# Score issue order on the tensor engine in the differential-attention groups

A Trainium2 kernel in raw Bass, reviewed for correctness before it was run.

## The reference

~~~python
import math
import jax
import jax.numpy as jnp
from jax import lax
import numpy as np
D_MODEL = 1024
BATCH = 1
SEQ = 1024
DEPTH = 2
CTX_LEN = 256
GRID_W = 64
N_MIXERS = 2
NA_HEADS = 16
NA_HEAD_DIM = D_MODEL // NA_HEADS
NA_WIN_ROWS = 8
NA_WIN_COLS = 16
DIFF_HEADS = 8
DIFF_HEAD_DIM = D_MODEL // (2 * DIFF_HEADS)
ROPE_THETA = 10000.0
Q_BLOCK = 128
N_EXPERTS = 16
N_GROUPS = 4
EXPERTS_PER_GROUP = N_EXPERTS // N_GROUPS
TOP_K = 2
D_EXPERT = 1024
N_MOD = 6
NORM_EPS = 1e-6
N_NA_LAYERS = (DEPTH + 1) // 2
N_DIFF_LAYERS = DEPTH // 2
kernel_name = "hybrid_natten_diffattn_grouped_moe_dit"
def rms_norm(x, g):
    xf = x.astype(jnp.float32)
    y = xf * lax.rsqrt(jnp.mean(xf * xf, axis=-1, keepdims=True) + NORM_EPS)
    return (y * g.astype(jnp.float32)).astype(x.dtype)
def modulate(h, shift, scale):
    return h * (1 + scale) + shift
def to_heads(t, n_heads, head_dim):
    b, n, _ = t.shape
    return t.reshape(b, n, n_heads, head_dim).transpose(0, 2, 1, 3)
def from_heads(t):
    b, h, n, d = t.shape
    return t.transpose(0, 2, 1, 3).reshape(b, n, h * d)
def axial_rope(n_tokens, head_dim):
    t = jnp.arange(n_tokens)
    row = (t // GRID_W).astype(jnp.float32)
    col = (t % GRID_W).astype(jnp.float32)
    n_freq = head_dim // 4
    inv_freq = ROPE_THETA ** (-jnp.arange(n_freq, dtype=jnp.float32) / n_freq)
    ang = jnp.concatenate([row[:, None] * inv_freq, col[:, None] * inv_freq], axis=-1)
    return jnp.cos(ang), jnp.sin(ang)
def apply_rope(x, cos, sin):
    cos = cos.astype(x.dtype)
    sin = sin.astype(x.dtype)
    x1, x2 = jnp.split(x, 2, axis=-1)
    return jnp.concatenate([x1 * cos - x2 * sin, x1 * sin + x2 * cos], axis=-1)
def dense_attention(q, k, v, scale):
    s = jnp.einsum("bhqd,bhkd->bhqk", q, k).astype(jnp.float32) * scale
    p = jax.nn.softmax(s, axis=-1).astype(v.dtype)
    return jnp.einsum("bhqk,bhkd->bhqd", p, v)
def neighbourhood_attention(hl, hc, w_qkv, w_o, rpb, ctx_out):
    b, s, _ = hl.shape
    rows = s // GRID_W
    wr = min(NA_WIN_ROWS, rows)
    n_band = wr * GRID_W
    scale = NA_HEAD_DIM ** -0.5
    ql, kl, vl = [to_heads(t, NA_HEADS, NA_HEAD_DIM) for t in jnp.split(hl @ w_qkv, 3, axis=-1)]
    qc, kc, vc = [to_heads(t, NA_HEADS, NA_HEAD_DIM) for t in jnp.split(hc @ w_qkv, 3, axis=-1)]
    kl_rows = kl.reshape(b, NA_HEADS, rows, GRID_W, NA_HEAD_DIM)
    vl_rows = vl.reshape(b, NA_HEADS, rows, GRID_W, NA_HEAD_DIM)
    q_blocks = ql.reshape(b, NA_HEADS, rows, GRID_W, NA_HEAD_DIM).transpose(2, 0, 1, 3, 4)
    row_ids = jnp.arange(rows)
    row_start = jnp.clip(row_ids - wr // 2, 0, rows - wr)
    col = jnp.arange(GRID_W)
    col_start = jnp.clip(col - NA_WIN_COLS // 2, 0, GRID_W - NA_WIN_COLS)
    in_window = (col[None, :] >= col_start[:, None]) & (col[None, :] < col_start[:, None] + NA_WIN_COLS)
    band_mask = jnp.broadcast_to(in_window[:, None, :], (GRID_W, wr, GRID_W)).reshape(GRID_W, n_band)
    n_dc = 2 * NA_WIN_COLS - 1
    dc_idx = jnp.clip(col[None, :] - col[:, None] + NA_WIN_COLS - 1, 0, n_dc - 1)
    rpb_flat = rpb.reshape(NA_HEADS, -1)
    def row_block(args):
        q, r, r0 = args
        k = lax.dynamic_slice_in_dim(kl_rows, r0, wr, axis=2).reshape(b, NA_HEADS, n_band, NA_HEAD_DIM)
        v = lax.dynamic_slice_in_dim(vl_rows, r0, wr, axis=2).reshape(b, NA_HEADS, n_band, NA_HEAD_DIM)
        dr_idx = r0 + jnp.arange(wr) - r + NA_WIN_ROWS - 1
        bias_idx = (dr_idx[None, :, None] * n_dc + dc_idx[:, None, :]).reshape(GRID_W, n_band)
        bias = rpb_flat[:, bias_idx].astype(jnp.float32)
        s_nb = jnp.einsum("bhqd,bhkd->bhqk", q, k).astype(jnp.float32) * scale + bias
        s_nb = jnp.where(band_mask, s_nb, -jnp.inf)
        s_ctx = jnp.einsum("bhqd,bhkd->bhqk", q, kc).astype(jnp.float32) * scale
        p = jax.nn.softmax(jnp.concatenate([s_nb, s_ctx], axis=-1), axis=-1).astype(v.dtype)
        return (jnp.einsum("bhqk,bhkd->bhqd", p[..., :n_band], v)
                + jnp.einsum("bhqk,bhkd->bhqd", p[..., n_band:], vc))
    o = lax.map(row_block, (q_blocks, row_ids, row_start))
    o = o.transpose(1, 2, 0, 3, 4).reshape(b, NA_HEADS, s, NA_HEAD_DIM)
    yl = from_heads(o) @ w_o
    yc = from_heads(dense_attention(qc, kc, vc, scale)) @ w_o if ctx_out else None
    return yl, yc
def diff_lambda_init(layer_idx):
    return 0.8 - 0.6 * math.exp(-0.3 * (layer_idx - 1))
def diff_attention(hl, hc, w_qkv, w_o, lam, subln_g, lam_init, cos, sin, ctx_out):
    b, s, _ = hl.shape
    scale = DIFF_HEAD_DIM ** -0.5
    def project(h):
        n = h.shape[1]
        q, k, v = jnp.split(h @ w_qkv, 3, axis=-1)
        q = q.reshape(b, n, DIFF_HEADS, 2, DIFF_HEAD_DIM).transpose(0, 2, 3, 1, 4)
        k = k.reshape(b, n, DIFF_HEADS, 2, DIFF_HEAD_DIM).transpose(0, 2, 3, 1, 4)
        v = to_heads(v, DIFF_HEADS, 2 * DIFF_HEAD_DIM)
        return q, k, v
    ql, kl, vl = project(hl)
    qc, kc, vc = project(hc)
    ql = apply_rope(ql, cos, sin)
    kl = apply_rope(kl, cos, sin)
    lam_f = lam.astype(jnp.float32)
    lam_full = jnp.exp(jnp.sum(lam_f[0] * lam_f[1])) - jnp.exp(jnp.sum(lam_f[2] * lam_f[3])) + lam_init
    def diff_map(q, k, v):
        sc = jnp.einsum("bhiqd,bhikd->bhiqk", q, k).astype(jnp.float32) * scale
        p = jax.nn.softmax(sc, axis=-1)
        a = (p[:, :, 0] - lam_full * p[:, :, 1]).astype(v.dtype)
        return jnp.einsum("bhqk,bhkd->bhqd", a, v)
    k_all = jnp.concatenate([kl, kc], axis=3)
    v_all = jnp.concatenate([vl, vc], axis=2)
    nb = s // Q_BLOCK
    q_blocks = ql.reshape(b, DIFF_HEADS, 2, nb, Q_BLOCK, DIFF_HEAD_DIM).transpose(3, 0, 1, 2, 4, 5)
    o = lax.map(lambda q: diff_map(q, k_all, v_all), q_blocks)
    o = o.transpose(1, 2, 0, 3, 4).reshape(b, DIFF_HEADS, s, 2 * DIFF_HEAD_DIM)
    def finish(t):
        return from_heads(rms_norm(t, subln_g) * (1 - lam_init)) @ w_o
    yl = finish(o)
    yc = finish(diff_map(qc, kc, vc)) if ctx_out else None
    return yl, yc
def grouped_moe(h, router_w, router_b, w_gate, w_up, w_down):
    t = h.shape[0]
    scores = jax.nn.sigmoid((h @ router_w).astype(jnp.float32))
    sel = (scores + router_b.astype(jnp.float32)).reshape(t, N_GROUPS, EXPERTS_PER_GROUP)
    group_score = jnp.sum(lax.top_k(sel, 2)[0], axis=-1)
    group = jnp.argmax(group_score, axis=-1)
    sel_in = jnp.take_along_axis(sel, group[:, None, None], axis=1)[:, 0]
    _, local = lax.top_k(sel_in, TOP_K)
    expert = group[:, None] * EXPERTS_PER_GROUP + local
    gate = jnp.take_along_axis(scores, expert, axis=-1)
    gate = gate / jnp.sum(gate, axis=-1, keepdims=True)
    flat_e = expert.reshape(-1)
    order = jnp.argsort(flat_e)
    tok = order // TOP_K
    sizes = jnp.bincount(flat_e, length=N_EXPERTS).astype(jnp.int32)
    xs = h[tok]
    a = lax.ragged_dot(xs, w_gate, sizes)
    u = lax.ragged_dot(xs, w_up, sizes)
    y = lax.ragged_dot(jax.nn.silu(a) * u, w_down, sizes)
    y = y * gate.reshape(-1)[order][:, None].astype(y.dtype)
    return jnp.zeros_like(h).at[tok].add(y.astype(h.dtype))
def setup_inputs(seed: int = 0) -> dict:
    key = jax.random.key(seed)
    ks = jax.random.split(key, 19)
    d = D_MODEL
    inv = d ** -0.5
    def normal(k, shape, std):
        return jax.random.normal(k, shape, jnp.float32) * std
    return {
        "x": normal(ks[0], (BATCH, SEQ, d), 1.0),
        "c": normal(ks[1], (BATCH, d), 1.0),
        "ctx": normal(ks[2], (BATCH, CTX_LEN, d), 1.0),
        "c_ctx": normal(ks[3], (d,), 1.0),
        "mod_w": normal(ks[4], (DEPTH, d, N_MOD * d), 0.5 * inv),
        "mod_b": normal(ks[5], (DEPTH, N_MOD * d), 0.02),
        "norm_mix": 1.0 + normal(ks[6], (DEPTH, d), 0.02),
        "norm_ffn": 1.0 + normal(ks[7], (DEPTH, d), 0.02),
        "w_qkv": normal(ks[8], (DEPTH, d, 3 * d), inv),
        "w_o": normal(ks[9], (DEPTH, d, d), inv),
        "na_rpb": normal(ks[10], (N_NA_LAYERS, NA_HEADS, 2 * NA_WIN_ROWS - 1, 2 * NA_WIN_COLS - 1), 0.1),
        "diff_lambda": normal(ks[11], (N_DIFF_LAYERS, 4, DIFF_HEAD_DIM), 0.1),
        "diff_subln": 1.0 + normal(ks[12], (N_DIFF_LAYERS, 2 * DIFF_HEAD_DIM), 0.02),
        "router_w": normal(ks[13], (d, N_EXPERTS), inv),
        "router_b": normal(ks[14], (N_EXPERTS,), 0.01),
        "expert_w_gate": normal(ks[15], (DEPTH, N_EXPERTS, d, D_EXPERT), inv),
        "expert_w_up": normal(ks[16], (DEPTH, N_EXPERTS, d, D_EXPERT), inv),
        "expert_w_down": normal(ks[17], (DEPTH, N_EXPERTS, D_EXPERT, d), D_EXPERT ** -0.5),
        "final_norm": 1.0 + normal(ks[18], (d,), 0.02),
    }
def reference(x, c, ctx, c_ctx, mod_w, mod_b, norm_mix, norm_ffn, w_qkv, w_o, na_rpb, diff_lambda,
              diff_subln, router_w, router_b, expert_w_gate, expert_w_up, expert_w_down, final_norm):
    b, s, d_model = x.shape
    cos, sin = axial_rope(s, DIFF_HEAD_DIM)
    c_act = jax.nn.silu(c)
    c_ctx_act = jax.nn.silu(c_ctx)
    xl, xc = x, ctx
    for i in range(DEPTH):
        last = i == DEPTH - 1
        mod_l = jnp.split((c_act @ mod_w[i] + mod_b[i])[:, None, :], N_MOD, axis=-1)
        mod_c = jnp.split((c_ctx_act @ mod_w[i] + mod_b[i])[None, None, :], N_MOD, axis=-1)
        hl = modulate(rms_norm(xl, norm_mix[i]), mod_l[0], mod_l[1])
        hc = modulate(rms_norm(xc, norm_mix[i]), mod_c[0], mod_c[1])
        j = i // N_MIXERS
        if i % N_MIXERS == 0:
            yl, yc = neighbourhood_attention(hl, hc, w_qkv[i], w_o[i], na_rpb[j], not last)
        else:
            yl, yc = diff_attention(hl, hc, w_qkv[i], w_o[i], diff_lambda[j], diff_subln[j],
                                    diff_lambda_init(i + 1), cos, sin, not last)
        xl = xl + mod_l[2] * yl
        hl = modulate(rms_norm(xl, norm_ffn[i]), mod_l[3], mod_l[4])
        if last:
            y = grouped_moe(hl.reshape(-1, d_model), router_w, router_b,
                            expert_w_gate[i], expert_w_up[i], expert_w_down[i])
            xl = xl + mod_l[5] * y.reshape(b, s, d_model)
        else:
            xc = xc + mod_c[2] * yc
            hc = modulate(rms_norm(xc, norm_ffn[i]), mod_c[3], mod_c[4])
            n_lat = b * s
            tokens = jnp.concatenate([hl.reshape(-1, d_model), hc.reshape(-1, d_model)], axis=0)
            y = grouped_moe(tokens, router_w, router_b, expert_w_gate[i], expert_w_up[i], expert_w_down[i])
            xl = xl + mod_l[5] * y[:n_lat].reshape(b, s, d_model)
            xc = xc + mod_c[5] * y[n_lat:].reshape(xc.shape)
    return rms_norm(xl, final_norm)
_drawn_inputs = setup_inputs
def setup_inputs(seed=0):
    import zlib
    import numpy as np
    out = dict(_drawn_inputs(seed))
    spreads = {}
    factors = {'norm_mix': 3.398, 'na_rpb': 4.908, 'diff_subln': 8.0, 'final_norm': 2.908}
    for name, (base, spread) in spreads.items():
        noise = np.random.default_rng([zlib.crc32(name.encode()), seed]).standard_normal(out[name].shape)
        drawn = base * np.exp(spread * noise) if base else spread * noise
        out[name] = jnp.asarray(drawn.astype(out[name].dtype))
    for name, factor in factors.items():
        out[name] = (out[name] * factor).astype(out[name].dtype)
    return out
~~~

## The kernel before

This version passed the check below.

Parts that the change does not touch are left out, as marked.

~~~python
import math
from contextlib import ExitStack
import concourse.bass as bass
import numpy as np
from concourse import mybir
F32 = mybir.dt.float32
I32 = mybir.dt.int32
ACT = mybir.ActivationFunctionType
ALU = mybir.AluOpType
AX = mybir.AxisListType
P = 128
D = 1024
KD = D // P
SEQ, CTX = 1024, 256
LT, CT = SEQ // P, CTX // P
NT = LT + CT
NTOK = SEQ + CTX
GRID_W = 64
HALF = 512
NMOD = 6
NE, NG, EPG = 16, 4, 4
EPS = 1e-6
NEG = -1.0e30
HD = 64
SCALE = HD ** -0.5
GROUPS = D // P
WIN_ROWS, WIN_COLS = 8, 16
GRID_H = SEQ // GRID_W
BLOCK_W = P // GRID_H
NEAR = 3 * P
DROWS = 2 * GRID_H - 1
TILES = (NT, LT)
ROOMS = ((160, 320, 304, 240, 208, 160, 160, 144, 144, 144, 144, 128, 128, 128, 128),
         (144, 272, 224, 208, 208, 176, 144, 128, 128, 128, 128, 128, 128, 64, 64))
NARROW = 64
FIXED = NE - 1
FIRST = (FIXED, FIXED - 1)
REST = (P, NARROW)
RANKS = (tuple(range(FIXED)), (0, 1, 13, 2, 14, *range(3, 13)))
ITEMS = tuple(tuple(r[n] for n in o) for r, o in zip(ROOMS, RANKS))
BLOCKS0 = tuple([sum(-(-m // P) for m in r[:n]) for n in range(NE)] for r in ITEMS)
SLOT0 = tuple([n * P for n in b] for b in BLOCKS0)
RESTS = tuple(2 * TILES[l] * P // REST[l] + NE for l in range(2))
SLOTS = tuple(SLOT0[l][FIXED] + (RESTS[l] + 1) * P for l in range(2))
NBLOCKS = tuple(n // P for n in SLOTS)
ROOM_MAX = max(max(r) for r in ROOMS)
ROOM0 = max(r[0] for r in ITEMS)
LAM_INIT = 0.8 - 0.6 * math.exp(-0.3 * (2 - 1))
C_ID, C_TRI, C_ONE, C_PERM = 0, 128, 256, 384
C_EDGE = 512
C_INT = C_EDGE + P
C_P4 = C_INT + NEAR
C_P16 = C_P4 + NG
C_THR = C_P16 + NE
C_IOTA = C_THR + 16
C_HALF = C_IOTA + 64
C_KEY = C_HALF + 16
C_ROOM = C_KEY + NE
C_SLOT0 = C_ROOM + 2 * NE
C_RANK = C_SLOT0 + 2 * NE
C_ALL = C_RANK + 2 * NE
def shape_constants():
# ... lines 63 to 93 left out
    trig = np.concatenate([np.tile(cos, (4, 1)), np.concatenate([-sin, sin, -sin, sin])], axis=1)
    tok = np.concatenate([np.arange(NT)[None, :] * P + p[:, None], np.tile(np.arange(P), (P, 1)), np.tile(1 + np.arange(ROOM0), (P, 1))], axis=1)
# ... lines 96 to 111 left out
def build(nc, a):
    out = a["out"]
    dram = lambda name, shape, dt=F32: nc.dram_tensor(name, shape, dt, kind="Internal").ap()
# ... lines 115 to 125 left out
    def sb(c, name, shape, dt=F32):
        return c.enter_context(nc.sbuf_tensor(unique(name), shape, dt))
    stage_sems = []
    software = {"slots_cleared", "x_gathered", *(f"y_in{n}" for n in range(LT))}
    def sem(c, name):
        handle = nc.alloc_semaphore(name=unique(name))
# ... lines 132 to 134 left out
    with top:
# ... lines 136 to 143 left out
        ps = top.enter_context(nc.psum_tensor("ps", [P, 8 * HALF], F32))
# ... lines 145 to 150 left out
        QUART = 32
        UNIT = 4 * HALF
# ... lines 153 to 166 left out
        def modulation():
            with ExitStack() as c:
                cc = sb(c, "cc", [P, 2, KD])
                W = sb(c, "mod_pieces", [P, 4, 2, UNIT])
# ... lines 171 to 228 left out
        EARLY = (("q", 0, 512), ("k", 0, 512), ("q", 512, 512), ("k", 512, 512))
        EARLY_BANK = (0, 1, 2, 7)
# ... lines 231 to 239 left out
        def normed(l, mode, T, source, hT=None, rw=None, attn=None, wq=None, w_in=None):
            with ExitStack() as c:
# ... lines 242 to 253 left out
                if source is None:
                    loads = X_LOADS
                    s_toep = sem(c, "toep_out")
                if mode != "final":
                    s_tr, s_eva, s_evd, s_rt, s_rw = (sem(c, n) for n in (
                        "h_transposed", "hT_low", "hT_high", "routed", "router_in"))
                if source == "combine":
                    YR = 5 if mode == "mix" else T
# ... lines 262 to 269 left out
                B, A = (3, 4) if mode == "ffn" else (0, 1)
                streams = 2 if T > LT else 1
                NROWS = 16 if mode == "final" else 32 * streams
# ... lines 273 to 280 left out
                L_SQ, L_RS, L_SC, L_H, L_TR, L_EV, L_RT = 1, 1, 2, 2, 3, 3, 4
                @block.sync
                def _(sp):
                    if mode == "final":
                        sp.dma_start(ab[:, 0, :], a["final_norm"].partition_broadcast(P)).then_inc(s_rows, 16)
                    elif source is not None and not by_column:
# ... lines 287 to 305 left out
                    if mode != "mix":
                        for t in range(T):
                            sp.wait_ge(s_h, t + 1)
                            if mode == "final":
                                sp.dma_start(grid_rows(out[0], t), hr[:, t % 3, :]).then_inc(s_st[t % 3], 16)
                            else:
# ... lines 312 to 315 left out
                def _(pe):
# ... lines 317 to 357 left out
                    for u in step_range:
                        if source == "project" and at(u, 0):
                            project(u)
                        if by_column and at(u, L_TR):
                            scaled_columns(u - L_TR)
                        elif mode != "final" and at(u, L_TR):
                            transposes(u - L_TR)
                        if mode == "ffn" and at(u, L_RT):
# ... lines 366 to 373 left out
                def _(act):
                    for u in step_range:
                        if at(u, L_SQ):
# ... lines 377 to 385 left out
                            nc.scalar.activation(junk[:, :], x[:, t, :], ACT.Square, accum_out=ss[:, t:t + 1]).then_inc(s_ss, 1)
                        if mode != "final" and at(u, L_EV):
                            t = u - L_EV
                            act.wait_ge(s_tr, 2 * t + 1)
# ... lines 390 to 405 left out
                def _(dve):
                    if source == "project":
                        dve.wait_ge(wo_in, 16 * (4 + streams))
                    for u in step_range:
# ... lines 410 to 429 left out
                        elif at(u, L_SC):
                            t = u - L_SC
                            if t >= 3:
                                if mode != "final":
                                    dve.wait_ge(s_tr, 2 * (t - 3) + 2)
                                if mode != "mix":
# ... lines 436 to 439 left out
                            nc.vector.scalar_tensor_tensor(out=hr[:, t % 3, :], in0=x[:, t, :], scalar=rstd[:, t:t + 1],
                                                           in1=ab[:, 2 * (t >= LT), :], op0=ALU.mult, op1=ALU.mult
                                                           ).then_inc(s_h if mode == "final" else s_sc, 1)
                            if mode == "mix":
                                dve.wait_ge(s_sc, 2 * t + 1 if source is None else t + 1)
                                w = HALF if source is None else 0
                                nc.vector.tensor_tensor(hr[:, t % 3, w:D], hr[:, t % 3, w:D], ab[:, 2 * (t >= LT) + 1, w:D],
                                                        ALU.add).then_inc(s_sc if source is None else s_h, 1)
                        if mode != "final" and at(u, L_EV) and on_act(u - L_EV) == 1:
                            t = u - L_EV
                            dve.wait_ge(s_tr, 2 * t + 2)
# ... lines 451 to 497 left out
        def neighbourhood(hT, oT, wo_in, wq, w_in):
            with ExitStack() as c:
                qT = sb(c, "na_qT", [P, 2, NTOK])
                kT = sb(c, "na_kT", [P, 2, NTOK])
                V = sb(c, "na_V", [P, 2, NT, P])
                KW = 5 * P
# ... lines 504 to 510 left out
                T_INT, T_EDGE, T_ALL = 0, NEAR + CTX, 2 * (NEAR + CTX)
                tb = sb(c, "bias_table", [P, 2, T_ALL])
                rest = ys.rearrange("(p n) (b d) -> p (n b) d", p=P, d=HALF)
                CLEARS = -(-rest.shape[1] // 16)
                zeros = rows[:, 3, 0:HALF]
                UNITS = ((0, 1), (0, 2), (1, 0), (1, 1), (1, 2))
                NPIECE, RING = 4 * len(UNITS), 3
# ... lines 518 to 533 left out
                NS = len(order)
                N_INT, N_LAT = 6, LT
                chunks = (("q", 0, 512), ("q", 512, 512), ("q", 1024, 256), ("k", 0, 512), ("k", 512, 512), ("k", 1024, 256),
                          ("v", 0, 4), ("v", 4, 4), ("v", 8, 2))
                NM, NQK = len(chunks), 6
                ahead = (*EARLY, ("q", 1024, 256), ("k", 1024, 256), ("v", 0, 4), ("v", 8, 2), ("v", 4, 4))
                ahead_bank = (*EARLY_BANK, 3, 4, 5, 6, 7)
                LATE = len(ahead) - 1
                PROJ = 7
# ... lines 543 to 557 left out
                NR = r0[-1]
                S = lambda h, c0, c1: ps[:, h * 2 * HALF + c0:h * 2 * HALF + c1]
                PT = lambda h: bank(4 + h)
                FIFTH = bank(6, P, 3 * P).rearrange("p (h n) -> p h n", h=2)
                O = bank(6, 0, P)
# ... lines 563 to 656 left out
                def _(pe):
# ... lines 658 to 670 left out
                    def project(g, n):
# ... lines 672 to 684 left out
                        m.then_inc(s_mm, 1)
                    def scores(g, par, i):
                        t = order[i]
                        if i == 0:
# ... lines 689 to 731 left out
                    def group(g, par, first=False, last=False, mod=False):
                        for i in range(NS):
                            values(g, par, i, first)
                            if i + 2 < NS:
                                scores(g, par, i + 2)
                            elif not last:
                                scores(g + 1, 1 - par, i + 2 - NS)
                            if mod and (g or i):
                                pe.wait_ge(s_part, g * NS + i)
# ... lines 741 to 749 left out
                    for n in range(len(EARLY), LATE):
# ... lines 751 to 754 left out
                        m.then_inc(s_mm, 1)
                    scores(0, 0, 0)
                    tiles(ahead_bank[LATE], ahead[LATE], range(2))
                    scores(0, 0, 1)
                    tiles(ahead_bank[LATE], ahead[LATE], range(2, 4)).then_inc(s_mm, 1)
                    transposes(0, 0, True)
# ... lines 761 to 860 left out
                            elif not last:
                                exps(g + 1, i + 2 - NS)
                            if i < NQK and not last:
                                act.wait_ge(s_mm, (g + 1) * NM + i + 1)
                                take(1 - par, chunks[i], PROJ)
                    for n in range(NQK):
                        act.wait_ge(s_mm, max(n + 1, len(EARLY)))
                        take(0, ahead[n], ahead_bank[n])
                    exps(0, 0)
                    take_probs(0, 0)
                    exps(0, 1)
                    with act.Fori(0, GROUPS // 2 - 1) as gg:
                        for par in range(2):
                            group(gg * 2 + par, par)
                    group(GROUPS - 2, 0)
                    group(GROUPS - 1, 1, last=True)
        def differential(hT, oT, wo_in, wq, w_in):
            with ExitStack() as c:
                qT = sb(c, "df_qT", [P, 2, SEQ])
                kT = sb(c, "df_kT", [P, 2, NTOK])
                V = sb(c, "df_V", [P, 2, NT, P])
                rq = sb(c, "df_raw_qk", [P, 2, HALF])
                trig = sb(c, "trig", [P, 2, SEQ])
                flat = rows[:, :, :].rearrange("p r d -> p (r d)")
                pT = flat[:, 0:NTOK]
                pr = (flat[:, NTOK:2 * NTOK], sb(c, "df_second", [P, NTOK])[:, :])
                spare = (kT[:, 0, :], V[:, 0, :, :].rearrange("p t n -> p (t n)"))
                maps = lambda g, t: spare if isinstance(g, int) and g == GROUPS - 1 and t % 2 else pr
                zero = sb(c, "df_zero", [P, 1])
                mx = sb(c, "df_max", [P, 2, 3])
                nmx = sb(c, "df_negmax", [P, 2])
                ls = sb(c, "df_sum", [P, 2])
                rl = sb(c, "df_suminv", [P, 2, 2])
                cf = sb(c, "df_weight", [P, 1])
                lam = sb(c, "lam", [P, 4, HD])
                lamt = sb(c, "lamt", [P, 2, HD])
                lams = sb(c, "lams", [P, 6])
                gsub = sb(c, "gsub", [P, 1])
                oraw = sb(c, "df_out", [P, 2, P])
                osq = sb(c, "df_square", [P, P])
                oss = sb(c, "df_sumsq", [P, 3])
                osb = sb(c, "df_normed", [P, 2, P])
                s_mm, s_qk, s_v, s_S, s_pre, s_max, s_exp, s_T, s_pT, s_o, s_cf, s_dif, s_on, s_osb, s_oTp, s_oT, s_rop, s_sin, s_cos, s_rot, s_lin, s_lam, s_zero = (
                    sem(c, n) for n in ("df_projected", "df_qk_taken", "df_v_taken", "df_scores", "df_scores_taken", "df_max", "df_exp",
                                        "df_transposed", "df_probsT_ready", "df_pv", "df_weight_steps", "df_combined", "df_norm_steps",
                                        "df_out_ready", "df_outT_psum", "df_outT", "df_partner", "df_sin", "df_cos", "df_rotated",
                                        "df_consts_in", "lambda_steps", "df_zero_set"))
                block = c.enter_context(nc.Block())
                chunks = [*EARLY, ("k", 1024, 256), ("v", 0, 4), ("v", 4, 4), ("v", 8, 2)]
                NM, NQK, NROT, NC = len(chunks), 5, 4, 6
                ahead = (*EARLY, ("k", 1024, 256), ("v", 0, 4), ("v", 8, 2), ("v", 4, 4))
                ahead_bank = (*EARLY_BANK, 3, 4, 5, 6)
                LATE = len(ahead) - 1
                PROJ, PARTNER = 7, 6
                pieces = ((0, 512), (512, 512), (SEQ, CTX))
                S = lambda m, n: bank((2 * n + m) % 4, 0, pieces[n][1])
                rounds = ((0, 4), (4, 8), (8, NT))
                NR = len(rounds)
                TB = lambda r: 4 + r % 2
                O = bank(6, 0, P)
                OT = bank(4, 2 * P, 3 * P)
                cols = lambda r: slice(chunks[r][1], chunks[r][1] + HALF)
                @block.sync
                def _(sp):
                    sp.dma_start(trig[:, :, :], a["trig"].rearrange("p (a n) -> p a n", a=2)).then_inc(s_lin, 16)
                    sp.dma_start(lam[:, :, :], a["diff_lambda"][0].rearrange("a d -> (a d)").partition_broadcast(P)
                                 .rearrange("p (a d) -> p a d", a=4)).then_inc(s_lin, 16)
                    sp.dma_start(gsub[:, :], a["diff_subln"][0].rearrange("(p a) -> p a", a=1)).then_inc(s_lin, 16)
                    src = a["w_qkv"][1].rearrange("(k p) n -> p k n", p=P)
                    for g in range(1, GROUPS):
                        for j in range(3):
                            sp.wait_ge(s_mm, (g - 1) * NM + (max(len(EARLY), 3) if g == 1 and j == 0 else (3, NQK, NM)[j]))
                            sp.dma_start(wq[:, j], src[:, :, g * P + j * D:(g + 1) * P + j * D]).then_inc(w_in[j], 16)
                    sp.wait_ge(s_mm, GROUPS * NM)
                    load_output_weights(sp, 1, hT, wo_in)
                @block.gpsimd
                def _(pool):
                    nc.gpsimd.memset(zero[:, :], 0.0).then_inc(s_zero, 1)
                    pool.wait_ge(s_lin, 48)
                    def cosine(g, r):
                        pool.wait_ge(s_rop, g * NROT + r + 1)
                        nc.gpsimd.tensor_tensor(rq[:, r % 2, :], rq[:, r % 2, :], trig[:, 0, cols(r)], ALU.mult).then_inc(s_cos, 1)
                    def power(g, t):
                        pool.wait_ge(s_on, g * 4 * LT + 4 * t + 3)
                        nc.gpsimd.tensor_tensor(oss[:, 2:3], oss[:, 1:2], con[:, C_HALF:C_HALF + 1], ALU.pow).then_inc(s_on, 1)
                    def group(g, last):
                        for t in range(LT):
                            if 1 <= t <= NROT and not last:
                                cosine(g + 1, t - 1)
                            power(g, t)
                    for r in range(NROT):
                        cosine(0, r)
                    with pool.Fori(0, GROUPS - 1) as g:
                        group(g, False)
                    group(GROUPS - 1, True)
                @block.tensor
                def _(pe):
                    def some(b, z, ks):
                        kind, c0, w = z
                        for k in ks:
                            m = nc.tensor.matmul(bank(b, 0, w), wq[:, 0 if kind == "q" else 1, k, :], hT[:, k, c0:c0 + w],
                                                 start=k == 0, stop=k == KD - 1)
                        return m
                    def tiles(b, z, which):
                        kind, c0, w = z
                        for t in which:
                            for k in range(KD):
                                m = nc.tensor.matmul(bank(b, t * P, (t + 1) * P), hT[:, k, (c0 + t) * P:(c0 + t + 1) * P],
                                                     wq[:, 2, k, :], start=k == 0, stop=k == KD - 1)
                        return m
                    def project(g, n, part):
                        kind, c0, w = chunks[n]
                        if part == 0:
                            if n in (0, 1, NQK):
                                pe.wait_ge(w_in["qkv".index(kind)], (g + 1) * 16)
                            if n == 0:
                                pe.wait_ge(s_v, g * 3)
                            elif n <= NQK:
                                pe.wait_ge(s_qk, g * NQK + n)
                            else:
                                pe.wait_ge(s_v, g * 3 + n - NQK)
                        if kind == "v":
                            m = tiles(PROJ, chunks[n], range(w // 2) if part == 0 else range(w // 2, w))
                        else:
                            m = some(PROJ, chunks[n], range(KD // 2) if part == 0 else range(KD // 2, KD))
                        if part:
                            m.then_inc(s_mm, 1)
                    def partner(g, r, b):
                        pe.wait_ge(s_qk, g * NQK + r + 1)
                        nc.tensor.matmul(bank(b), con[:, C_PERM:C_PERM + P], rq[:, r % 2, :], start=True, stop=True).then_inc(s_rop, 1)
                    def scores(g, par, t, which, deep=False):
                        for n in which:
                            c0, w = pieces[n]
                            for m in range(2):
                                if n == 2:
                                    pe.wait_ge(s_pre, (g * LT + t) * NC + m + 1)
                                r = slice(m * HD, (m + 1) * HD)
                                if deep and n < 2:
                                    pe.wait_ge(s_pre, (g * LT + t) * NC + m - (3 if n else 1))
                                nc.tensor.matmul(S(m, n), qT[r, par, t * P:(t + 1) * P], kT[r, par, c0:c0 + w], start=True, stop=True).then_inc(s_S, 1)
                    def transposes(g, t, r):
                        if r == 0:
                            pe.wait_ge(s_dif, g * LT + t + 1)
                        i0, i1 = rounds[r]
                        for i in range(i0, i1):
                            mm = nc.tensor.transpose(bank(TB(r), (i - i0) * P, (i - i0 + 1) * P), maps(g, t)[0][:, i * P:(i + 1) * P], ident)
                        mm.then_inc(s_T, 1)
                    def pv(g, par, t, first):
                        pe.wait_ge(s_pT, (g * LT + t + 1) * NR)
                        if not first or t:
                            pe.wait_ge(s_on, (g * LT + t) * 4 - 3)
                        for i in range(NT):
                            mm = nc.tensor.matmul(O, pT[:, i * P:(i + 1) * P], V[:, par, i, :], start=i == 0, stop=i == NT - 1)
                        mm.then_inc(s_o, 1)
                    def out_transpose(g, t):
                        pe.wait_ge(s_osb, g * LT + t + 1)
                        nc.tensor.transpose(OT, osb[:, t % 2, :], ident).then_inc(s_oTp, 1)
                    def group(g, par, first=False, last=False):
                        for t in range(LT):
                            final = last and t == LT - 1
                            nxt = (g, par, t + 1) if t + 1 < LT else (g + 1, 1 - par, 0)
                            if t == LT - 1 and not last:
                                pe.wait_ge(s_rot, g * NROT + 2 * NROT)
                                pe.wait_ge(s_qk, g * NQK + 2 * NQK)
                            if not final:
                                scores(*nxt, (0, 1))
                            pe.wait_ge(s_pT, (g * LT + t) * NR + 1)
                            if t:
                                out_transpose(g, t - 1)
                            elif not first:
                                out_transpose(g - 1, LT - 1)
                            transposes(g, t, 2)
                            if not final:
                                scores(*nxt, (2,))
                            if 1 <= t <= NROT and not last:
                                pe.wait_ge(s_on, (g * LT + t) * 4 - 3)
                                partner(g + 1, t - 1, PARTNER)
                            if not last:
                                project(g + 1, t, 0)
                            if 1 <= t <= NROT and not last:
                                pe.wait_ge(s_sin, g * NROT + NROT + t)
                            if t == 0:
                                pe.wait_ge(s_v, g * 3 + 3)
                            pv(g, par, t, first)
                            if not last:
                                project(g + 1, t, 1)
                            if not final:
                                if t or not first:
                                    pe.wait_ge(s_oT, g * LT + t)
                                transposes(nxt[0], nxt[2], 0)
                                transposes(nxt[0], nxt[2], 1)
                    def last_group(g, par):
                        for t in range(LT):
                            if t == 0:
                                scores(g, par, 1, (0, 1))
                            elif t + 2 < LT:
                                scores(g, par, t + 2, (0, 1), deep=True)
                            pe.wait_ge(s_pT, (g * LT + t) * NR + 1)
                            if t:
                                out_transpose(g, t - 1)
                            else:
                                out_transpose(g - 1, LT - 1)
                            transposes(g, t, 2)
                            if t == 0:
                                scores(g, par, 1, (2,))
                                scores(g, par, 2, (0, 1), deep=True)
                                pe.wait_ge(s_v, g * 3 + 3)
                            elif t + 2 < LT:
                                scores(g, par, t + 2, (2,))
                            pv(g, par, t, False)
                            if t == 0:
                                scores(g, par, 2, (2,))
                            if t + 1 < LT:
                                pe.wait_ge(s_oT, g * LT + t)
                                transposes(g, t + 1, 0)
                                transposes(g, t + 1, 1)
                    pe.sem_inc(s_mm, len(EARLY))
                    some(ahead_bank[4], ahead[4], range(KD)).then_inc(s_mm, 1)
                    for r in range(2):
                        partner(0, r, EARLY_BANK[r])
                    pe.wait_ge(w_in[2], 16)
                    tiles(ahead_bank[5], ahead[5], range(4)).then_inc(s_mm, 1)
                    for r in range(2, NROT):
                        partner(0, r, EARLY_BANK[r])
                    tiles(ahead_bank[6], ahead[6], range(2)).then_inc(s_mm, 1)
                    pe.wait_ge(s_rot, NROT)
                    pe.wait_ge(s_qk, NQK)
                    scores(0, 0, 0, (0, 1, 2))
                    tiles(ahead_bank[LATE], ahead[LATE], range(4)).then_inc(s_mm, 1)
                    pe.wait_ge(s_v, 2)
                    transposes(0, 0, 0)
                    transposes(0, 0, 1)
                    group(0, 0, first=True)
                    group(1, 1)
                    with pe.Fori(1, GROUPS // 2 - 1) as gg:
                        for par in range(2):
                            group(gg * 2 + par, par)
                    group(GROUPS - 2, 0)
                    last_group(GROUPS - 1, 1)
                    pe.wait_ge(s_oT, GROUPS * LT - 1)
                    out_transpose(GROUPS - 1, LT - 1)
                @block.scalar
                def _(act):
                    act.wait_ge(s_lam, 2)
                    nc.scalar.activation(lams[:, 2:4], lams[:, 0:2], ACT.Exp).then_inc(s_lam, 1)
                    def take(g, par, n, b):
                        kind, c0, w = chunks[n]
                        act.wait_ge(s_mm, g * NM + n + 1)
                        if n < NROT:
                            if n >= 2:
                                act.wait_ge(s_rot, g * NROT + n - 1)
                            dst = rq[:, n % 2, :]
                        else:
                            dst = kT[:, par, c0:c0 + w]
                        nc.scalar.activation(dst, bank(b, 0, w), ACT.Copy, scale=SCALE if kind == "q" else 1.0).then_inc(s_qk, 1)
                    def exps(g, t):
                        act.wait_ge(s_max, g * LT + t + 1)
                        for m in range(2):
                            nc.scalar.activation(maps(g, t)[m], maps(g, t)[m], ACT.Exp, bias=nmx[:, m:m + 1], accum_out=ls[:, m:m + 1]).then_inc(s_exp, 1)
                    def take_probs(g, t, r):
                        i0, i1 = rounds[r]
                        act.wait_ge(s_T, (g * LT + t) * NR + r + 1)
                        nc.scalar.activation(pT[:, i0 * P:i1 * P], bank(TB(r), 0, (i1 - i0) * P), ACT.Copy).then_inc(s_pT, 1)
                    def outT(g, t):
                        act.wait_ge(s_oTp, g * LT + t + 1)
                        act.wait_ge(s_lam, 6)
                        nc.scalar.activation(oT[:, bass.ds(g * NTOK + t * P, P)], OT, ACT.Copy, scale=gsub[:, 0:1]).then_inc(s_oT, 1)
                    def group(g, par, first=False, last=False):
                        for t in range(LT):
                            take_probs(g, t, 2)
                            if t:
                                outT(g, t - 1)
                            elif not first:
                                outT(g - 1, LT - 1)
                            if last:
                                if t == 0:
                                    exps(g, 1)
                                if t + 2 < LT:
                                    exps(g, t + 2)
                            elif t + 1 < LT:
                                exps(g, t + 1)
                            else:
                                exps(g + 1, 0)
                            if t < NQK and not last:
                                take(g + 1, 1 - par, t, PROJ)
                            for r in range(2):
                                if t + 1 < LT:
                                    take_probs(g, t + 1, r)
                                elif not last:
                                    take_probs(g + 1, 0, r)
                    for n in range(NQK):
                        take(0, 0, n, ahead_bank[n])
                    exps(0, 0)
                    take_probs(0, 0, 0)
                    take_probs(0, 0, 1)
                    group(0, 0, first=True)
                    group(1, 1)
                    with act.Fori(1, GROUPS // 2 - 1) as gg:
                        for par in range(2):
                            group(gg * 2 + par, par)
                    group(GROUPS - 2, 0)
                    group(GROUPS - 1, 1, last=True)
                    outT(GROUPS - 1, LT - 1)
                @block.vector
                def _(dve):
                    dve.wait_ge(s_lin, 48)
                    for n in range(2):
                        nc.vector.tensor_tensor_reduce(out=lamt[:, n, :], in0=lam[:, 2 * n, :], in1=lam[:, 2 * n + 1, :],
                                                       scale=1.0, scalar=0.0, op0=ALU.mult, op1=ALU.add,
                                                       accum_out=lams[:, n:n + 1]).then_inc(s_lam, 1)
                    dve.wait_ge(s_lam, 3)
                    nc.vector.tensor_tensor(lams[:, 4:5], lams[:, 2:3], lams[:, 3:4], ALU.subtract).then_inc(s_lam, 1)
                    dve.wait_ge(s_lam, 4)
                    nc.vector.tensor_scalar(lams[:, 5:6], lams[:, 4:5], LAM_INIT, -1.0, ALU.add, ALU.mult).then_inc(s_lam, 1)
                    nc.vector.tensor_scalar(gsub[:, :], gsub[:, :], 1.0 - LAM_INIT, None, ALU.mult).then_inc(s_lam, 1)
                    dve.wait_ge(s_lam, 6)
                    dve.wait_ge(s_zero, 1)
                    def take_values(g, par, n, b, z=None):
                        kind, t0, w = z or chunks[n]
                        dve.wait_ge(s_mm, g * NM + n + 1)
                        nc.vector.tensor_copy(V[:, par, t0:t0 + w, :], bank(b, 0, w * P).rearrange("p (t n) -> p t n", n=P)).then_inc(s_v, 1)
                    def sine(g, par, r, b):
                        kind, c0, w = chunks[r]
                        dst = (qT if kind == "q" else kT)[:, par, cols(r)]
                        dve.wait_ge(s_rop, g * NROT + r + 1)
                        nc.vector.tensor_tensor(dst, bank(b), trig[:, 1, cols(r)], ALU.mult).then_inc(s_sin, 1)
                    def rotate(g, par, r):
                        kind, c0, w = chunks[r]
                        dst = (qT if kind == "q" else kT)[:, par, cols(r)]
                        dve.wait_ge(s_sin, g * NROT + r + 1)
                        dve.wait_ge(s_cos, g * NROT + r + 1)
                        nc.vector.tensor_tensor(dst, dst, rq[:, r % 2, :], ALU.add).then_inc(s_rot, 1)
                    def maxima(g, t):
                        at = (g * LT + t) * NC
                        for n, (c0, w) in enumerate(pieces):
                            for m in range(2):
                                dve.wait_ge(s_S, at + 2 * n + m + 1)
                                nc.vector.tensor_tensor_reduce(out=maps(g, t)[m][:, c0:c0 + w], in0=S(m, n), in1=zero[:, 0:1].to_broadcast([P, w]),
                                                               scale=1.0, scalar=NEG, op0=ALU.add, op1=ALU.max,
# ... lines 1200 to 1274 left out
        def experts(l, ring, p_in, token, gate, xg, s_xg):
            FB = D // P
            CM = ROOM_MAX
            F = FIRST[l]
            LASTB = BLOCKS0[l][F]
            NB = -(-CM // P)
# ... lines 1281 to 1293 left out
            OLD = F if REST[l] == NARROW else 0
            OLD_ST = 32 * OLD
# ... lines 1296 to 1299 left out
            LAST_STEPS = 8
            with ExitStack() as c:
# ... lines 1302 to 1333 left out
                T = TILES[l]
                W = T * NE
                NB_ALL = NBLOCKS[l]
# ... lines 1337 to 1342 left out
                sc, sel, msel, oh1, oh2, ohs, cum, pos, t16 = (r(n, W) for n in (
                    "scores", "sel", "masked", "first", "second", "chosen", "before", "pos", "t16"))
                hi, lo, g4a, g4b, gw = (r(n, T * NG * 2) for n in ("hi", "lo", "g4a", "g4b", "gw"))
                t1, gt = r("t1", T), r("gt", T * 2)
# ... lines 1347 to 1366 left out
                TWICE = bank(7, 0, NB_ALL)
                GX, TOK, GC = bank(5, 0, NB_ALL), bank(5, NB_ALL, 2 * NB_ALL), bank(4, 0, NB_ALL)
                bc = lambda ap, shape: ap.to_broadcast(shape)
                CH_OH, CH_BLK, CH_GATE, CH_FIRST, CH_END, CH_TABLE = [0], [0, 0], [0], [0, 0], [0], [0]
# ... lines 1371 to 1377 left out
                def _(dve):
# ... lines 1379 to 1382 left out
                    TE = lambda z: z[:, 0:W].rearrange("p (t e) -> p t e", e=NE)
                    TGE = lambda z: z[:, 0:W].rearrange("p (t g e) -> p t g e", g=NG, e=EPG)
                    TG = lambda z: z[:, 0:T * NG].rearrange("p (t g) -> p t g", g=NG)
# ... lines 1386 to 1506 left out
                    def item_tables():
# ... lines 1508 to 1512 left out
                        END = F + RESTS[l] + 1
# ... lines 1514 to 1654 left out
                    def item(j):
                        if narrow(j):
                            return narrow_item(j)
                        C = room(j)
# ... lines 1659 to 1824 left out
                def _(pe):
# ... lines 1826 to 1934 left out
                    def item(j):
                        if narrow(j):
                            return narrow_item(j)
                        C = room(j)
# ... lines 1939 to 2006 left out
                def _(act):
# ... lines 2008 to 2018 left out
                    def item(j):
                        if narrow(j):
                            return narrow_item(j)
                        C = room(j)
# ... lines 2023 to 2060 left out
        X_LOADS = ((0, 2), (2, 5), (5, LT), (LT, NT))
# ... lines 2062 to 2092 left out
_INS = ["x", "c", "ctx", "c_ctx", "mod_w", "mod_b", "norm_mix", "norm_ffn", "w_qkv", "w_o", "diff_lambda", "diff_subln",
        "router_w", "router_b", "expert_w_gate", "expert_w_up", "expert_w_down", "final_norm"]
def kernel(**inputs):
# ... lines 2096 to 2107 left out
    for name, v in host.items():
        arrays[f"in_{name}"] = v
        args[name] = nc.dram_tensor(f"in_{name}", v.shape, _mybir.dt.from_np(v.dtype), kind="ExternalInput").ap()
    args["out"] = nc.dram_tensor("out_0", (1, SEQ, D), _mybir.dt.float32, kind="ExternalOutput").ap()
# ... lines 2112 to 2115 left out
~~~

## The change

The change makes the tensor engine issue all three key pieces of the next tile's scores in one run, `scores(*nxt, (0, 1, 2))`, at the head of each trip of `group`. The short context piece no longer waits behind the previous output's transpose and the third round of probability transposes. The vector engine can then run its maxima over the whole next tile without a break, and ACT can start the next exponentials sooner. The arithmetic, the banks and the number of semaphore increments stay the same.

~~~diff
--- before.py
+++ after.py
@@ -1022,17 +1022,15 @@
                             if t == LT - 1 and not last:
                                 pe.wait_ge(s_rot, g * NROT + 2 * NROT)
                                 pe.wait_ge(s_qk, g * NQK + 2 * NQK)
                             if not final:
-                                scores(*nxt, (0, 1))
+                                scores(*nxt, (0, 1, 2))
                             pe.wait_ge(s_pT, (g * LT + t) * NR + 1)
                             if t:
                                 out_transpose(g, t - 1)
                             elif not first:
                                 out_transpose(g - 1, LT - 1)
                             transposes(g, t, 2)
-                            if not final:
-                                scores(*nxt, (2,))
                             if 1 <= t <= NROT and not last:
                                 pe.wait_ge(s_on, (g * LT + t) * 4 - 3)
                                 partner(g + 1, t - 1, PARTNER)
                             if not last:
~~~

## The check

The check is the build for the chip, then a run in the instruction-level simulator with its race detector on. The run must end, and the outputs must be finite and agree with the reference within bounds. The ways it can end:

A. it passes
B. a data race: two accesses to the same memory (SBUF, PSUM or DRAM) that nothing orders, a PSUM bank conflict among them
C. a semaphore race: a wait that different increments can meet, or an increment or clear that is not ordered with a wait and can change what the wait sees
D. deadlock or hang: instructions wait on each other for ever, whether the build finds the cycle, the simulator stops, or the run times out
E. NaN or inf turns up in an output or on the way
F. wrong values: finite, but they differ from the reference by more than the check allows
G. a read of memory that was never written or still holds another tile's data, or an access out of bounds
H. the build refuses the kernel: no space, an operand or instruction that the hardware rules do not allow, or a check of the builder such as low-precision accumulation
I. the chip stops the program with an error

## The review, before the run

**Score banks.** `S(m, n)` is bank `(2 * n + m) % 4`, so piece 2 reuses banks 0 and 1 from piece 0. The wait inside `scores`, `s_pre >= (g * LT + t) * NC + m + 1`, still holds piece 2 until the maxima have taken piece 0. Pieces 0 and 1 of the next tile follow `transposes(g, t, 0)`, which waits for `s_dif`, so the old scores are consumed. Safe.

**Counts.** `s_S` still rises six times per tile, in the order of pieces 0, 1, 2. `s_T`, `s_oTp`, `s_rop` and `s_mm` keep their counts. Safe.

**Banks 4 and 6.** Round 2 goes to bank 4 after `s_pT >= (g * LT + t) * NR + 1`. `OT` uses other columns of that bank. `partner` and `O` in bank 6 keep their waits. Safe.

**Deadlock.** PE now waits for the maxima of tile t+1 before it issues `out_transpose(t-1)` and `transposes(g, t, 2)`.
- The old order already required `osb(t-1)` before piece 2 of those maxima. As `maxima` is one unbroken loop, DVE must produce `osb(t-1)` before it.
- Pool's `power(g, t-1)` needs only partners from earlier trips.
- ACT's `take_probs(g, t, 2)` blocks on PE, but the maxima do not need it.
- A cycle would need DVE to wait, before calling `maxima(g, t+1)`, for something that PE issues only after these scores, such as round 2 of tile t's `s_T` or `s_pT` or the output transpose's `s_oTp`. The shown part of `maxima` waits only on `s_S`. Its callers are not shown, so this risk remains.

**The probability maps (least trusted).** In `group`, `maps(g, t)` is `pr` for every tile, so consecutive tiles share one buffer. `maxima(g, t+1)` copies scores into `maps(g, t)[m][:, c0:c0 + w]`. It must not overwrite map 0 before PE has transposed tile t out of it.

The pieces (0–511, 512–1023, 1024–1279) match `rounds` (blocks 0–3, 4–7, 8–9) column for column. The visible guard before each write is `dve.wait_ge(s_S, at + 2 * n + m + 1)`. It protects the old tile only through PE program order; the Trainium skill's TensorE page says matmuls complete in issue order.
- Pieces 0 and 1: rounds 0 and 1 of tile t are issued at the end of the previous trip, before these scores. Still ordered.
- Piece 2, before: `transposes(g, t, 2)` preceded `scores(*nxt, (2,))`, so the score increment implied that columns 1024–1279 had been read.
- Piece 2, after: its scores precede `transposes(g, t, 2)`, so their increment says nothing about those reads.

Take g=2, t=3, which is tile 19, with tile 20 next. PE passes `s_pre` 121 and 122 and issues piece 2, raising `s_S` to 125 and 126. Only then does it wait for `s_pT >= 58` and for `s_osb`, and transpose blocks 8 and 9, which raises `s_T` to 60. DVE may write `pr[0][:, 1024:1280]` as soon as `s_S` is 125. None of the waits shown orders that write with the transpose read, in either direction.

ACT's `take_probs(g, t, 2)` orders the later exponentials after round 2, but not the DVE write. Map 1 is not transposed, so only map 0 is exposed. This happens on all eight trips of groups 0 to 6. At g=6, t=7 the next tile is (7, 0), which still maps to `pr`.

DVE must first finish two 512-column copies of piece 1, so the values may come out right by timing. A detector that follows ordering should still report it. `last_group` keeps `scores(g, par, t + 2, (2,))` after `transposes(g, t, 2)`, which fits a design that relies on this order.

**Numerics and shapes.** Unchanged. No new operand form and no unwritten read.

Chances: A 6, B 74, C 1, D 15, E 0.5, F 2, G 0.5, H 0.5, I 0.5.
Forecast: B.

## The result

The version failed with a data race.

~~~text
RaceCondition: Single-core race (core 0)
WRITE(rows) without proper synchronization with prior op READ(rows) which is PE instruction #6868, but this WRITE is only synchronized with PE instructions through #6866.
Prior Instruction I-12605 :  PE Matmult wait:S[df_probsT_ready]>=1 out=[dt.float32@ps_set+2048:[[4096, 128], [1, 128]]] in=[dt.float32@con_set:[[1252, 128], [1, 128]], dt.float32@rows_set+2304:[[4096, 128], [1, 128]]] start_tensor_calc=True stop_tensor_calc=True is_transpose=True tile_size=(128, 128) tile_position=(0, 0) 
Current Instruction I-16419 : DVE TENSOR_TENSOR_REDUCE_ADD_MAX wait:S[df_scores]>=11 out=[dt.float32@rows_set+2304:[[4096, 128], [1, 256]], dt.float32@df_max_set+2:[[6, 128], [1, 1]]] in=[dt.float32@ps_set:[[4096, 128], [1, 256]], dt.float32@df_zero_set:[[1, 128], [0, 256]], -1000000000000000000000000000000, 1] isa_opcode=174 verify=True op_name=TENSOR_TENSOR_REDUCE_ADD_MAX rd1_en=True subdim=0 shape=CustomDveShape.TTSS imm2=0.0 row=1 perf_max=0 stateful=False 
~~~

## The repair

A later version passed the same check. Against the failing version:

~~~diff
--- before.py
+++ after.py
@@ -1186,18 +1186,20 @@
                         kind, c0, w = chunks[r]
                         dst = (qT if kind == "q" else kT)[:, par, cols(r)]
                         dve.wait_ge(s_sin, g * NROT + r + 1)
                         dve.wait_ge(s_cos, g * NROT + r + 1)
                         nc.vector.tensor_tensor(dst, dst, rq[:, r % 2, :], ALU.add).then_inc(s_rot, 1)
                     def maxima(g, t):
                         at = (g * LT + t) * NC
                         for n, (c0, w) in enumerate(pieces):
                             for m in range(2):
+                                if n == 2 and m == 0 and g * LT + t and (t == 0 or g < GROUPS - 1):
+                                    dve.wait_ge(s_T, (g * LT + t) * NR)
                                 dve.wait_ge(s_S, at + 2 * n + m + 1)
                                 nc.vector.tensor_tensor_reduce(out=maps(g, t)[m][:, c0:c0 + w], in0=S(m, n), in1=zero[:, 0:1].to_broadcast([P, w]),
                                                                scale=1.0, scalar=NEG, op0=ALU.add, op1=ALU.max,
                                                                accum_out=mx[:, m, n:n + 1]).then_inc(s_pre, 1)
                         dve.wait_ge(s_pre, at + NC)
                         nc.vector.tensor_reduce(nmx[:, :], mx[:, :, :], AX.X, ALU.max, negate=True).then_inc(s_max, 1)
                     def combine(g, t):
                         n = g * LT + t
                         dve.wait_ge(s_exp, 2 * n + 2)
~~~

## Why

**The fault.** In `group`, every tile uses the same maps: `maps(g, t)` is `pr` except on odd tiles of the last group. `maxima` for the next tile copies raw scores into the buffer from which PE transposes the current tile's map 0. Before the change, `scores(*nxt, (2,))` stood after `transposes(g, t, 2)`. A DVE wait on the piece-2 score therefore also covered those reads, through PE's own order. With `scores(*nxt, (0, 1, 2))` at the head of the trip, the score is issued before the reads, and its increment of `s_S` says nothing about them.

**The message, counted out.**
- DVE waits for `df_scores` >= 11. In `maxima` the wait is `at + 2 * n + m + 1`. With `at` = 6, n=2, m=0 this is 11: g=0, t=1, piece 2, map 0.
- Its output is `rows_set+2304`, 256 wide. `pr[0]` starts at NTOK = 1280, and 1280 + 1024 = 2304, so these are map 0's context columns.
- The PE instruction reads `rows_set+2304`, 128 wide. That is block 8, since 1280 + 8·128 = 2304, and it writes `ps_set+2048`, the start of bank 4. It is the first transpose of round 2.
- It waits for `df_probsT_ready` >= 1, which is `(g * LT + t) * NR + 1` at g=0, t=0. In that trip `first` is true, so no `out_transpose` comes between.

The first tile gives `s_S` six increments, and piece 2 of the second tile gives the eleventh and twelfth. The reading that fits is that #6866 is the map-0 score, #6867 the map-1 score and #6868 the transpose. DVE is synchronized only through #6866, so the reported read lies two instructions past what the wait covers. The numbering is inferred from the code order; the message does not name #6866 or #6867.

Pieces 0 and 1 do not race. Rounds 0 and 1 of the current tile are issued before the next tile's scores, so their `s_S` increments still cover the reads.

**The repair.** Before piece 2 of map 0, DVE now executes `dve.wait_ge(s_T, (g * LT + t) * NR)`. Each tile adds NR = 3 to `s_T`, so this value is reached by round 2 of the tile before; for the write in the message it is 3. The increment sits on the last transpose of the round, `mm.then_inc(s_T, 1)`, so blocks 8 and 9 have both been read. This orders the write after the read and is a cure, not a way to quiet the checker. PE's new order stays.

The wait is needed only at m=0, because `transposes` reads only `maps(g, t)[0]`.

The condition limits where the wait is issued:
- `g * LT + t` leaves out the very first tile, which has no predecessor.
- `(t == 0 or g < GROUPS - 1)` leaves out tiles 1 to 7 of the last group. There the maps alternate: from tile 2 on, the buffer's earlier user is tile t−2, and the unchanged `last_group` issues that tile's round 2 before the piece-2 score; tile 1 goes to `spare`, which no earlier tile used as a map. Tile 0 of that group still shares `pr` with the last tile of group 6, so it keeps the wait.

Both added lines belong to the cure. Moving `scores(*nxt, (2,))` back after `transposes(g, t, 2)` is the earlier passing arrangement.

**Not settled.** The message lists the read as the prior operation, so it shows missing order, not a wrong value. Whether any value would have come out wrong is not run. Whether `g` is ever a hardware loop variable in `maxima` is not visible, since its callers are not printed; the later version's pass shows only that the condition works as it is called.

## On a chip

It could do harm: if PE is held at its `s_pT` wait while DVE runs ahead, DVE overwrites tile t's context probabilities with raw scores of tile t+1, and PE transposes the wrong numbers without an error. This rests on the code and on the Trainium skill's architecture overview, which says engines run in parallel and that unsynchronized access to the same memory is a real hazard. How often the timing would lose the race is not run.

## The review in hindsight

The review was right in both letter and cause. The deciding step was to ask what the existing wait on `s_S` had been protecting besides its own operand: "It protects the old tile only through PE program order". It also matched the score pieces to the transpose rounds column for column. That cleared pieces 0 and 1 and left piece 2 of map 0, the exact bytes in the message.

Its worked example, tile 19 followed by tile 20, has the same shape as the reported pair, tile 0 followed by tile 1. The claim that all eight trips of groups 0 to 6 are exposed fits the repair's condition, which covers exactly the successors of those tiles.

The review left 15 for a deadlock because the callers of `maxima` are not printed. The later version keeps the same PE order, adds one more DVE wait and passes, so that doubt is closed by a run, not by code that could be read here.

## What to carry to other kernels

When an instruction that increments a semaphore is moved earlier on an in-order engine, list everything that stood before it and now stands after it. A waiter on that semaphore may have relied on those instructions too, for example to reuse a buffer they read. Match the bytes the waiter reads and writes against the accesses that were passed over, and where they conflict add a wait on the passed-over instruction's own completion, after checking that this instruction does not itself wait for the waiter. Unchanged increment counts and safe PSUM banks say nothing about such an implied order.
